# A change to a kernel

A Trainium2 kernel in raw Bass. Each change is traced through the code before it is run; then its result is given, and at the end why.

## The inputs

From the reference program:

~~~python
D_MODEL = 2048
BATCH = 1
SEQ = 256
DEPTH = 2
PLE_DIM = 256
ROPE_THETA = 10000.0
NORM_EPS = 1e-6
Q_BLOCK = 128
NEG = -1e30
FORCE = 1e6
GLA_HEADS = 8
GLA_DK = 64
GLA_DV = 128
GLA_GATE_RANK = 16
GLA_TAU = 16.0
GLA_CHUNK = 64
MLA_HEADS = 8
MLA_Q_RANK = 512
MLA_KV_RANK = 512
MLA_NOPE = 128
MLA_ROPE = 64
MLA_V = 128
NSA_HEADS = 16
NSA_KV_GROUPS = 4
NSA_HPG = NSA_HEADS // NSA_KV_GROUPS
NSA_HEAD_DIM = 128
NSA_CMP_LEN = 32
NSA_CMP_STRIDE = 16
NSA_SEL_LEN = 64
NSA_SEL_TOPK = 16
NSA_WINDOW = 512
NSA_SEL_QCHUNK = 32
FFN_HIDDEN = -(-8 * D_MODEL // (3 * 256)) * 256
AB_SPLITS = (GLA_HEADS * GLA_DK, GLA_HEADS * GLA_DK, GLA_HEADS * GLA_DV, GLA_HEADS * GLA_DV,
             GLA_GATE_RANK, MLA_Q_RANK, MLA_KV_RANK, MLA_ROPE)
AB_IN = sum(AB_SPLITS)
AB_MIX = GLA_HEADS * GLA_DV + MLA_HEADS * MLA_V
NSA_KV_W = NSA_KV_GROUPS * NSA_HEAD_DIM
NSA_SPLITS = (NSA_HEADS * NSA_HEAD_DIM,) + (NSA_KV_W,) * 6 + (3 * NSA_HEADS,)
NSA_IN = sum(NSA_SPLITS)
~~~

The reference program's inputs, by name, type and shape:

~~~text
x: float32 [1, 256, 2048]
p: float32 [2, 1, 256, 256]
positions: int32 [1, 256]
ln_mix_pre: float32 [2, 2048]
ln_mix_post: float32 [2, 2048]
ln_ffn_pre: float32 [2, 2048]
ln_ffn_post: float32 [2, 2048]
ab_w_in: float32 [1, 2048, 4176]
gla_w_alpha_up: float32 [1, 16, 512]
gla_b_alpha: float32 [1, 512]
gla_norm_w: float32 [1, 128]
mla_q_norm_w: float32 [1, 512]
mla_w_uq: float32 [1, 512, 1536]
mla_kv_norm_w: float32 [1, 512]
mla_w_ukv: float32 [1, 512, 2048]
ab_w_out: float32 [1, 2048, 2048]
nsa_w_in: float32 [1, 2048, 5168]
nsa_b_gate: float32 [1, 48]
nsa_cmp_pos: float32 [1, 2, 32, 128]
nsa_cmp_w1: float32 [1, 2, 4096, 128]
nsa_cmp_w2: float32 [1, 2, 128, 128]
nsa_w_out: float32 [1, 2048, 2048]
ffn_w_gate: float32 [2, 2048, 5632]
ffn_w_up: float32 [2, 2048, 5632]
ffn_w_down: float32 [2, 5632, 2048]
ple_w_gate: float32 [2, 2048, 2048]
ple_b_gate: float32 [2, 2048]
ple_w_proj: float32 [2, 256, 2048]
~~~

## The kernel

This version passes the check below. Parts that the changes do not touch are left out, as marked.

~~~python
from contextlib import ExitStack
import numpy as np
import concourse.bass as bass
from concourse import mybir
from concourse.alu_op_type import AluOpType as ALU
F32 = mybir.dt.float32
F32R = mybir.dt.float32r
U32 = mybir.dt.uint32
I32 = mybir.dt.int32
ACT = mybir.ActivationFunctionType
AX = mybir.AxisListType
P = 128
D = 2048
SEQ = 256
NT = SEQ // P
KC = D // P
# ... lines 17 to 21 left out
CMP_LEN, CMP_STRIDE, NCMP = 32, 16, 15
MLA_SCALE = float((128 + 64) ** -0.5)
NSA_SCALE = float(128 ** -0.5)
GELU_C = float(2.0 * np.sqrt(2.0 / np.pi))
# ... lines 26 to 30 left out
PI_IN = 3.1415925
ZC0, ZC1, ZC2, QG, UQN, UQR, UKK, UKV, KG, VG, GG, OUT0 = 0, 1, 2, 3, 4, 6, 7, 9, 11, 12, 14, 16
FFN0 = OUT0 + 6
# ... lines 34 to 40 stand in the diff
GATE = tuple(f + FFN_SLOTS + 2 for f in FFNS)
NSLOTS = GATE[1] + 4
W_GT = 48
W_ZC = 1104 // 3
W_VG = (512 + W_GT) // 2
TQ = {}
# ... lines 47 to 49 left out
    TQ[_name] = _n
# ... lines 51 to 59 left out
def nsa_plan():
# ... lines 61 to 64 left out
    gaps = [(s, j) for s in range(SQ + 1, OUT1 + 2) for j in range(4)][2:]
    assert len(gaps) == NSA_STEPS + 2
    for t, gap in enumerate(gaps):
# ... lines 68 to 95 stand in the diff
    def loop(self, s):
        self.less = 4 * s - BASE[s]
    def __call__(self, s):
# ... lines 99 to 101 left out
    def place(self, s, j):
        return (BASE[s] + j if isinstance(s, int) else j - self.less) % 4
# ... lines 104 to 107 left out
class Steps:
    def __init__(self, eng, sem):
        self.eng, self.sem, self.n, self.i, self.per, self.base = eng, sem, 0, None, 0, 0
    def __call__(self, ins):
        ins.then_inc(self.sem, 1)
        self.n += 1
        self.eng.wait_ge(self.sem, self.n if self.i is None else self.n + self.i * self.per)
# ... lines 115 to 120 left out
def build(nc, T):
    def rows(a):
        return a.rearrange("(c p) n -> p c n", p=P)
    ab_in, ab_out = rows(T["ab_w_in"][0]), rows(T["ab_w_out"][0])
    uq, ukv = rows(T["mla_w_uq"][0]), rows(T["mla_w_ukv"][0])
    nsa_in, nsa_out = rows(T["nsa_w_in"][0]), rows(T["nsa_w_out"][0])
    wg, wu, wd, plg, plp = ([rows(T[n][i]) for i in range(2)] for n in (
        "ffn_w_gate", "ffn_w_up", "ffn_w_down", "ple_w_gate", "ple_w_proj"))
    w1_d = T["nsa_cmp_w1"]
    tok = lambda a: a.rearrange("(m p) d -> p m d", p=P)
    x_d, out_d = tok(T["x"][0]), tok(T["out"][0])
    p_d = [tok(T["p"][i, 0]) for i in range(2)]
    ctx = ExitStack()
    with ctx:
# ... lines 135 to 140 left out
        def sem(name):
            return ctx.enter_context(nc.semaphore(name))
        h = sb("h", [P, NT, D])
# ... lines 144 to 150 stand in the diff
        ident = sb("ident", [P, P])
        cmask = sb("cmask", [P, 3, P])
        lt = sb("lt", [P, P])
# ... lines 154 to 169 left out
        GE = sb("GE", [P, 2, 4, 32])
# ... lines 171 to 178 left out
        def zt(name, off, shape, dt=F32):
            assert off + int(np.prod(shape[1:])) * 4 <= ZS, name
            return nc.alloc_sbuf_tensor_at(name, shape, dt, offset=z0 + off)
# ... lines 182 to 198 left out
        vs, vw = zt("vs", 16384, [P, NT, 512]), zt("vw", 20480, [P, NT, 512])
        kcT, vcT = zt("kcT", 24576, [P, 4, SEQ]), zt("vcT", 28672, [P, 4, SEQ])
        ksT, kwT = zt("ksT", 32768, [P, 4, SEQ]), zt("kwT", 36864, [P, 4, SEQ])
# ... lines 202 to 208 stand in the diff
        PXh, PXl = zt("PXh", 51200, [P, 2, SEQ], F32R), zt("PXl", 53248, [P, 2, SEQ], F32R)
        XA, XB, PX = (XAh, XAl), (XBh, XBl), (PXh, PXl)
        XIN, XMID = (XA, XB), (XB, XA)
        PG = ctx.enter_context(nc.psum_tensor("PG", [P, 2, NT, 512], F32))
        MB = ctx.enter_context(nc.psum_tensor("MB", [P, 4, 512], F32))
# ... lines 214 to 216 left out
        pp_in, wbc_in, out_st = sem("pp_in"), sem("wbc_in"), sem("out_st")
        hi_ready, lo_ready = sem("hi_ready"), sem("lo_ready")
        unit_done, half_done = sem("unit_done"), sem("half_done")
        evac_a, evac_v = sem("evac_a"), sem("evac_v")
        tx_ps, tx_hi, tx_lo = sem("tx_ps"), sem("tx_hi"), sem("tx_lo")
# ... lines 222 to 226 left out
        sq_done = sem("sq_done")
        mul_done = sem("mul_done")
# ... lines 229 to 242 left out
        gb_ps, ge_a, ge_v = sem("gb_ps"), sem("ge_a"), sem("ge_v")
        gt_ps, gt_sb, gu_ps, gd_sb, gs_ok = (sem(n) for n in ("gt_ps", "gt_sb", "gu_ps", "gd_sb", "gs_ok"))
        at_zero, at_ps, at_ok, go_ps, go_sq, go_ok = (sem(n) for n in (
# ... lines 246 to 252 stand in the diff
        qe_ok, qt_ps, qt_sb = sem("qe_ok"), sem("qt_ps"), sem("qt_sb")
        cs_ps, cs_in, cs_e, cs_ok, cp_ps, pct_sb = (sem(n) for n in (
            "cs_ps", "cs_in", "cs_e", "cs_ok", "cp_ps", "pct_sb"))
# ... lines 256 to 259 left out
        def shape_of(s):
            return 4, 512 if not isinstance(s, int) else W_ZC if s <= ZC2 else W_VG if s in (SVW, SGT) else 512
# ... lines 262 to 264 left out
        def _(sp):
# ... lines 266 to 274 left out
            U = Ring()
            def unit(s, j, src, kc, ncol):
                if not (isinstance(s, int) and U(s) + j < 4):
                    sp.wait_ge(lo_ready, U(s) + (j - 3))
                place = U.place(s, j)
                dst = raw[:, place, 0:kc * ncol].rearrange("p (c n) -> p c n", c=kc)
                sp.dma_start(dst, src).then_inc(raw_in[place], 16)
            def k_units(s, w, col, ncol=512, kc=4, c0=0, wrap=KC):
                for j in range(4):
                    c = (c0 + j * kc) % wrap
                    unit(s, j, w[:, c:c + kc, bass.ds(col, ncol)], kc, ncol)
# ... lines 286 to 297 left out
            for n in range(7):
                src = uq[:, :, 512 * n:512 * n + 512] if n < 3 else ukv[:, :, 512 * (n - 3):512 * (n - 3) + 512]
                unit(UQN + n, 0, src, 4, 512)
            for n in range(5):
# ... lines 302 to 309 stand in the diff
                             nsa_out[:, 4 * part:4 * part + 4, 512 * panel:512 * panel + 512], 4, 512)
                    k_units(OUT1 + 3, nsa_out, 1536)
                for i in range(2):
# ... lines 313 to 323 left out
                U.loop(GATE[layer])
                with sp.Fori(0, 4) as i:
                    k_units(i + GATE[layer], plg[layer], i * 512)
# ... lines 327 to 335 stand in the diff
                            k_units(s, nsa_in, 2048 + 512 * kv[s], shape_of(s)[1])
                    U.loop(SQ)
                    with sp.Fori(0, 4) as i:
# ... lines 339 to 342 left out
            for m in range(NT):
                sp.wait_ge(h_ok, 8 + m)
                sp.dma_start(out_d[:, m, 1536:D], h[:, m, 1536:D]).then_inc(out_st, 16)
# ... lines 346 to 390 left out
        def _(pe):
            mm = nc.tensor.matmul
            pstep = Steps(pe, pe_step)
            U = Ring()
# ... lines 395 to 403 left out
            def unit(s, j, X, kc=4, ncol=512, need=None, par=None, pos=None, banks=None, fine=False, mid=None, half=False):
                pe.wait_ge(hi_ready, U(s) + (j + 1))
                par = s % 2 if par is None else par
                pos = j if pos is None else pos
                bank = (lambda m: PG[:, par, m, 0:ncol]) if banks is None else banks
                k = U.place(s, j) % 2
                def product(x, w, c, m):
                    chunk = max(pos, 0) * kc + c
                    return mm(bank(m), X[x][:, chunk, m * P:(m + 1) * P], w[:, k, c * ncol:(c + 1) * ncol],
                              start=x == 0 and w is wh and c == 0 and pos in (0, -1),
                              stop=w is wl and c == kc - 1 and pos in (3, -1))
                for c in range(kc):
                    if need is not None and (c == 0 or fine and c == 2):
                        pe.wait_ge(tx_hi, need - 1 + c // 2 if fine else need)
                    for m in range(NT):
                        last = product(0, wh, c, m)
                if mid and mid[0] == 1:
                    mid[1]()
                if need is not None:
                    pe.wait_ge(tx_lo, need)
                if half:
                    pe.wait_ge(lo_ready, U(s) + (j + 1))
                    for m in range(NT):
                        for x, w in ((1, wh), (0, wl)):
                            for c in range(kc):
                                last = product(x, w, c, m)
                        if m == 0:
                            last.then_inc(half_done, 1)
                else:
                    for x, w in ((1, wh), (0, wl)):
                        if w is wl:
                            pe.wait_ge(lo_ready, U(s) + (j + 1))
                        for c in range(kc):
                            for m in range(NT):
                                last = product(x, w, c, m)
                        if x == 1 and mid and mid[0] == 2:
                            mid[1]()
                last.then_inc(unit_done, 1)
# ... lines 442 to 454 left out
            def banks_free(s):
                if isinstance(s, int) and s < 2:
                    return
                pe.wait_ge(evac_a, s - 1)
                pe.wait_ge(evac_v, s - 1)
# ... lines 460 to 621 left out
            def gap(s, j):
# ... lines 623 to 628 left out
                if (s, j) == (UQR + 2, 0):
# ... lines 630 to 632 left out
                    pe.wait_ge(tx_lo, TQ["gla"])
# ... lines 634 to 638 left out
                if (s, j) in MLA_AT:
                    t = MLA_AT[(s, j)]
                    if t == 0:
                        pe.wait_ge(qrt_sb, 1)
                        pe.wait_ge(evac_a, UKK + 2)
                        pe.wait_ge(evac_v, UKK + 2)
                    if t == 2:
                        pe.wait_ge(evac_a, UKV + 2)
                        pe.wait_ge(evac_v, UKV + 2)
                    mla_step(t)
                if (s, j) in GLA_AT:
# ... lines 650 to 656 stand in the diff
                    layer = PP_AT[(s, j)]
                    pe.wait_ge(pp_in, 16 * layer + 16)
                    transpose_in(lambda c, m: pp[:, m, c * P:(c + 1) * P], 1, TQ[f"p{layer}"], bank0=3 * layer)
                if (s, j) in KT_AT:
                    k = KT_AT[(s, j)]
                    pe.wait_ge(ke_ok, k + 1)
                    if k == 1:
                        pe.wait_ge(evac_a, SVC + 1)
                    if k:
# ... lines 666 to 678 stand in the diff
                        for jj in range(4):
                            last = mm(MB[32 * jj:32 * jj + 32, 1, g * P:(g + 1) * P], GE[:, 1, g, :], w2s[:, 1, :],
# ... lines 681 to 692 left out
            nc.tensor.transpose(MB[:, 2, P:P + 64], vin2[:, :], ident[0:64, 0:64]).then_inc(vt_ps, 1)
            def fresh_in(q, quarter, ready):
                for b in (2 * quarter, 2 * quarter + 1):
                    if q or b >= 4:
                        pe.wait_ge(tx_lo, q + max(b - 3, 0))
# ... lines 698 to 711 left out
            def crossing(pr, X, q, ready, need=None):
# ... lines 713 to 715 left out
                def ready_and_free(b, m):
                    if b in (2, 3):
                        pe.wait_ge(evac_a, pr + 1)
# ... lines 719 to 723 left out
            for s in range(1, OUT0):
                banks_free(s)
                for j in range(units(s)):
# ... lines 727 to 736 left out
                    if (s, j) == (QG, 3):
                        pe.wait_ge(tx_lo, TQ["gla"])
                    gap(s, j)
# ... lines 740 to 753 stand in the diff
                            nsa_guard(OUT1 + panel)
                            banks_free(OUT1 + panel)
                        if (panel, part) == (2, 0):
                            pe.wait_ge(s_read, MLA_STEPS + NSA_STEPS)
                        pe.wait_ge(head_ok, 4 * part + 4)
# ... lines 759 to 766 stand in the diff
                crossing(PROJ[layer][0], XIN[layer], q, updated(20 * layer), need=q)
                U.loop(FFNS[layer])
                for g, n in enumerate(GROUPS):
                    b = ffn_base(layer, g)
                    q0 = TQ[f"hid{layer}"] + 2 * sum(GROUPS[:g])
                    def hid_in(p):
                        pe.wait_ge(evac_v, p * 2 + (b + 2))
# ... lines 774 to 818 left out
                            fresh_in(q, s - GATE[0] - 1, panel_here)
                for s in range(L1 + 1, OUT1):
# ... lines 821 to 839 stand in the diff
            A = nc.scalar.activation
            step = Steps(act, act_step)
            U = Ring()
            def flat(t):
                return t.rearrange("p a t -> p (a t)")
            def split(s, j, w=None):
                w = w or width(s)
                place = U.place(s, j)
                act.wait_ge(raw_in[place], U.landed(s, j))
                if not (isinstance(s, int) and U(s) + j < 2):
                    act.wait_ge(unit_done, U(s) + (j - 1))
                A(wh[:, place % 2, 0:w], raw[:, place, 0:w], ACT.Copy).then_inc(hi_ready, 1)
            def split_in(X, n, q, c0, col=None, b0=0, banks=2, bank0=0):
                for b in range(b0, b0 + n):
                    act.wait_ge(tx_ps, q + (b + 1))
                    src = MB[:, bank0 + b % banks, :]
                    if col is None:
                        A(flat(X[:, bass.ds(c0 + 2 * b, 2), :]), src, ACT.Copy).then_inc(tx_hi, 1)
                    else:
                        for c in range(2):
                            k = 2 * b + c
                            last = A(X[:, c0 + k, :], src[:, c * SEQ:(c + 1) * SEQ], ACT.Copy,
                                     scale=vcol[:, col + k:col + k + 1])
# ... lines 863 to 899 left out
            def nsa_stage(t):
                if t >= 2:
                    act.wait_ge(pv_done, MLA_STEPS + t - 1)
                    A(XMID[1][0][:, t - 2, :], MB[:, 2, 0:SEQ], ACT.Copy).then_inc(o_hi, 1)
                if t in CP_STEP:
                    g = CP_STEP[t]
                    act.wait_ge(cp_ps, g + 1)
                    A(PcT[:, g % 2, :], MB[:, 3, 0:SEQ], ACT.Copy).then_inc(pct_sb, 1)
                if t < NSA_STEPS:
                    exps(MLA_STEPS + t, SP1[t % 2])
                if 1 <= t <= NSA_STEPS:
                    act.wait_ge(pt_done, MLA_STEPS + t)
                    A(PT1[:, :, :], MB[:, 2:4, 0:384], ACT.Copy).then_inc(pt_sb, 1)
            def gla_stage(k):
                if k == 0:
                    act.wait_ge(ga_ps, 1)
                    A(loga[:, :, :], MB[:, 2:4, :], ACT.Copy).then_inc(ga_t, 1)
# ... lines 917 to 919 left out
                if k == 1:
                    act.wait_ge(gb_ps, 1)
                    A(E1[:, :, :], MB[:, 0:2, :], ACT.Exp).then_inc(ge_a, 1)
                    A(kinv[:, :, :], MB[:, 0:2, :], ACT.Exp, scale=-1.0).then_inc(ge_a, 1)
                    A(rt[:, :, :], MB[:, 2:4, :], ACT.Exp).then_inc(ge_a, 1)
                if k == 2:
                    act.wait_ge(gt_ps, 1)
                    A(flat(qdT[:, :, :]), flat(MB[:, 0:2, :]), ACT.Copy)
                    A(flat(kiT[:, :, :]), flat(MB[:, 2:4, :]), ACT.Copy).then_inc(gt_sb, 1)
                if k == 3:
                    act.wait_ge(gu_ps, 1)
# ... lines 931 to 936 stand in the diff
            def evac(s):
                act.wait_ge(unit_done, U.end(s))
                src = PG[:, s % 2, 0, :]
                if s in (ZC0, ZC1, ZC2):
                    if s == ZC0:
                        act.wait_ge(pw_done, 1)
                    scaled(zc[:, 0, W_ZC * s:W_ZC * (s + 1)], src[:, 0:W_ZC], 0)
                elif s in (UQN, UQN + 1, UKK, UKK + 1):
                    t, c = (QnT, 4 * (s - UQN)) if s < UKK else (KnT, 4 * (s - UKK))
                    A(flat(t[:, c:c + 2, :]), src, ACT.Copy).then_inc(evac_a, 1)
                elif s in (GG, GG + 1):
                    act.wait_ge(ge_v, 1)
                    if s == GG + 1:
                        act.wait_ge(evac_v, GG + 1)
                    act.wait_ge(rs_ok, 1)
                    for m in range(NT):
                        last = A(rt[:, m, :], PG[:, s % 2, m, :], ACT.Tanh, scale=rsh[:, 0, m:m + 1])
                    last.then_inc(evac_a, 1)
                elif s in COPY0:
                    t, c = COPY0[s]
                    w = shape_of(s)[1]
                    if s in (UKV, UKV + 1):
                        A(t[:, 0, c:c + w], src[:, 0:w], ACT.Copy).then_inc(evac_a, 1)
                    else:
                        scaled(t[:, 0, c:c + w], src[:, 0:w], 0 if s < L1 else 2)
# ... lines 962 to 971 stand in the diff
                    act.drain().then_inc(evac_a, 1)
                else:
                    act.drain().then_inc(evac_a, 1)
            def at_gap(k):
                if k == (QG, 2):
                    act.wait_ge(tx_ps, TQ["cqkv"] + 1)
# ... lines 978 to 980 left out
                    A(AL[0:16, :], MB[0:16, 2, 0:SEQ], ACT.Copy).then_inc(al_sb, 1)
                if k == (UQR + 2, 0):
# ... lines 983 to 985 left out
                    A(KrZ[0:64, 0, :], MB[0:64, 1, 0:SEQ], ACT.Copy)
                    A(KrZ[64:P, 1, :], MB[64:P, 1, 0:SEQ], ACT.Copy).then_inc(qrt_sb, 1)
                if k in MLA_AT:
# ... lines 989 to 1006 stand in the diff
                    if op == "qt":
                        act.wait_ge(qt_ps, g + 1)
                        A(flat(QT[:, g % 2, :, :]), flat(PG[:, (SQ + g) % 2, :, :]), ACT.Copy).then_inc(qt_sb, 1)
# ... lines 1010 to 1014 left out
                if k == (OUT1 + 1, 3):
                    act.wait_ge(head_ok, NSA_STEPS)
                    act.dma_start(wbc[:, :], T["ln_mix_post"][1:2, :].broadcast_to([P, D])).then_inc(wbc_in, 16)
                    act.dma_start(pp[:, :, :], p_d[1]).then_inc(pp_in, 16)
            def stage(s, j):
                if j == evac_stage(s):
                    evac(s - 1)
                if (s, j) == (ZC1, 1):
                    act.wait_ge(ang_ok, 1)
                    A(sinT[:, :, :], ang[:, :, :], ACT.Sin)
# ... lines 1025 to 1034 stand in the diff
                    (vin[48:64, :], T["ln_ffn_pre"][1].rearrange("(c k) -> c k", k=P)),
                    (vin[64:68, :], T["mla_q_norm_w"][0].rearrange("(c k) -> c k", k=P)),
                    (vin[68:72, :], T["mla_kv_norm_w"][0].rearrange("(c k) -> c k", k=P)),
# ... lines 1038 to 1043 left out
            A(vcol[:, :], MB[:, 2, 0:72], ACT.Copy).then_inc(vt_sb, 1)
            A(posT[:, :], MB[:, 2, P:P + 64], ACT.Copy).then_inc(vt_sb, 1)
            act.wait_ge(vt_sb, 2)
            split_in(XAh, 2, TQ["mix0"], 0, 0, 0, 4)
# ... lines 1048 to 1081 stand in the diff
                    src = PG[:, pr[i] % 2, :, :] if i % 2 else MB[:, 2:4, :]
                    A(PJ[:, :, i * 512:i * 512 + 512], src, ACT.Copy).then_inc(evac_a, 1)
                split(pr[0], 0, 1024)
                s = s0 + 3
                act.wait_ge(half_done, 2 * layer + 1)
                A(rt[:, 0, :], PG[:, s % 2, 0, :], ACT.Square, accum_out=ss[:, 0, 3:4]).then_inc(sq_done, 1)
                act.wait_ge(unit_done, U.end(s))
                A(rt[:, 1, :], PG[:, s % 2, 1, :], ACT.Square, accum_out=ss[:, 1, 3:4]).then_inc(evac_a, 1)
                split(pr[1], 0, 1024)
                act.wait_ge(evac_v, s + 1)
                act.dma_start(wbc[:, :], T["ln_ffn_post"][layer:layer + 1, :].broadcast_to([P, D]))\
                    .then_inc(wbc_in, 16)
# ... lines 1094 to 1097 left out
                for g, n in enumerate(GROUPS):
                    b = ffn_base(layer, g)
                    q0 = TQ[f"hid{layer}"] + 2 * sum(GROUPS[:g])
                    def gate_tanh(s):
                        act.wait_ge(unit_done, U.end(s))
                        act.wait_ge(evac_v, s)
# ... lines 1104 to 1108 left out
                    def down_panel(i, g, d):
# ... lines 1110 to 1115 left out
                        if g == 2:
                            act.wait_ge(add_done, i + (4 * layer + 1))
                            A(rt[:, 0, :], Fm[:, 0, bass.ds(i * 512, 512)], ACT.Square,
                              scale=rsq[:, 1 + 2 * layer, 0:1], accum_out=ss[:, 0, bass.ds(i, 1)]).then_inc(sq_done, 1)
                            act.wait_ge(evac_v, s + 1)
                            A(rt[:, 1, :], Fm[:, 1, bass.ds(i * 512, 512)], ACT.Square,
                              scale=rsq[:, 1 + 2 * layer, 1:2], accum_out=ss[:, 1, bass.ds(i, 1)]).then_inc(sq_done, 1)
# ... lines 1123 to 1207 left out
        def _(v):
            V = nc.vector
            step = Steps(v, dve_step)
            U = Ring()
            def flat(t):
                return t.rearrange("p a t -> p (a t)")
            def split(s, j, w=None):
                v.wait_ge(hi_ready, U(s) + (j + 1))
                w = w or width(s)
                place = U.place(s, j)
                k = place % 2
                V.tensor_tensor(wl[:, k, 0:w], raw[:, place, 0:w], wh[:, k, 0:w].bitcast(F32),
                                ALU.subtract).then_inc(lo_ready, 1)
# ... lines 1221 to 1321 left out
            def nsa_stage(t, meanwhile):
                if t >= 2:
                    v.wait_ge(o_hi, MLA_STEPS + t - 1)
                    hi, lo = XMID[1]
                    V.tensor_tensor(lo[:, t - 2, :], MB[:, 2, 0:SEQ], hi[:, t - 2, :].bitcast(F32),
                                    ALU.subtract).then_inc(head_ok, 1)
                if t < NSA_STEPS:
                    softmax(MLA_STEPS + t, SP1[t % 2], NSA_SCALE,
                            gates[:, :, 3 * t + 1:3 * t + 3], meanwhile).then_inc(p_ok, 1)
# ... lines 1331 to 1386 left out
            def evac(s):
                v.wait_ge(unit_done, U.end(s))
                cur[0] = s
                par = s % 2
# ... lines 1391 to 1412 left out
                elif s in COPY0:
                    t, c = COPY0[s]
                    w = shape_of(s)[1]
                    if s in (UKV, UKV + 1):
                        V.tensor_copy(t[:, 1, c:c + w], src[:, 0:w]).then_inc(evac_v, 1)
                    else:
                        scaled(t[:, 1, c:c + w], src[:, 0:w], 0 if s < L1 else 2)
                elif s == SVC:
                    scaled(KB[:, 1, 1, :], src, 2)
                    v.wait_ge(evac_v, s + 1)
                    v.sem_inc(ke_ok, 1)
                elif s in (SKC, SKS, SKW) or SQ <= s < SQ + 4:
                    if s >= SQ:
# ... lines 1426 to 1428 left out
                        dst, done = (lambda m: zq[:, g % 2, m, :]), qe_ok
                    else:
                        k = {SKC: 0, SKS: 2, SKW: 3}[s]
                        if k >= 2:
                            v.wait_ge(kt_ps, k - 1)
# ... lines 1434 to 1449 stand in the diff
                        V.tensor_scalar(vw[:, m, W_VG:512], PG[:, par, m, 0:512 - W_VG], r, None, ALU.mult)
                        last = V.scalar_tensor_tensor(gates[:, m, :], PG[:, par, m, 512 - W_VG:W_VG], r, gbias[:, :],
                                                      ALU.mult, ALU.add)
                    last.then_inc(evac_v, 1)
# ... lines 1454 to 1506 left out
            def angles():
# ... lines 1508 to 1521 left out
                V.tensor_scalar(kk[:, :, :], kk[:, :, :], TWO_PI / 4, None, ALU.add).then_inc(ang_ok, 1)
            early = set()
            def split_once(s, j):
                if (s, j) not in early:
                    split(s, j)
                    early.add((s, j))
            def at_gap(k):
                if k == (QG, 2):
                    split_in(XB, 4, TQ["cqkv"], 0, 64)
                if k in MLA_AT:
# ... lines 1532 to 1548 stand in the diff
                        r = slice(32 * jj, 32 * jj + 32)
                        last = V.tensor_copy(VB[r, :, jj, :], MB[r, 1, :].rearrange("p (g t) -> p g t", g=4))
                    last.then_inc(c2_v, 1)
                for op, g in NSA_AT.get(k, ()):
                    if op == "cs":
# ... lines 1554 to 1560 stand in the diff
                if (s, j) == (ZC1, 0):
                    norm_stats(0)
# ... lines 1563 to 1571 left out
                if (s, j) == (ZC2, 2):
                    v.wait_ge(evac_a, ZC1 + 1)
                    lowrank_sums(0)
                if (s, j) == (QG, 1):
                    v.wait_ge(evac_a, ZC2 + 1)
                    lowrank_sums(1)
                    V.tensor_scalar(pwi[:, 0:4], pwi[:, 0:4], 1.0 / 512, EPS, ALU.mult, ALU.add).then_inc(pw_req, 1)
# ... lines 1579 to 1581 left out
                    rope_kr()
                if (s, j) == (OUT0, 1):
# ... lines 1584 to 1596 stand in the diff
                        pos = posT[:, c:c + 16].rearrange("p (l g n) -> p l g n", g=1, n=1).broadcast_to([P, 16, 4, 15])
# ... lines 1598 to 1606 stand in the diff
            split(0, 0)
# ... lines 1608 to 1642 stand in the diff
                    V.tensor_tensor(Fm[:, 1, 1536:D], PG[:, s % 2, 1, :], wbc[:, 1536:D], ALU.mult).then_inc(evac_v, 1)
                    split(pr[1], 0, 1024)
                    v.wait_ge(evac_v, s + 1)
                    v.sem_inc(evac_v, 2)
                split(pr[0], 0, 1024)
                v.wait_ge(half_done, 2 * layer + 1)
                v.wait_ge(sq_done, 12 * layer + 4)
                V.tensor_tensor(Fm[:, 0, 1536:D], PG[:, s % 2, 0, :], wbc[:, 1536:D], ALU.mult).then_inc(mul_done, 1)
                v.wait_ge(mul_done, 4 * layer + 4)
                v.wait_ge(evac_a, s + 1)
# ... lines 1653 to 1657 left out
                for g, n in enumerate(GROUPS):
                    b = ffn_base(layer, g)
                    q0 = TQ[f"hid{layer}"] + 2 * sum(GROUPS[:g])
                    def silu(s):
                        v.wait_ge(evac_a, s + 1)
                        V.scalar_tensor_tensor(Eb[:, :, :], Eb[:, :, :], 1.0, PG[:, b % 2, :, :],
                                               ALU.add, ALU.mult).then_inc(evac_v, 1)
# ... lines 1665 to 1831 left out
~~~

## The check

Each version is built for the chip and then run in the instruction-level simulator with its race detector on. The run must end, and the outputs must be finite and agree with the reference within bounds. A version can fail by a data race, a semaphore race, a deadlock, NaN or inf, wrong values, a read of memory that it has not written, or a refusal by the build. The simulator fills memory that was never written with NaN and refuses most reads of bytes that still belong to an earlier tile. The race detector takes semaphore waits and drains, with what follows from them, as order. Queue order serves between TensorE's matmuls and transposes, except in the row-tile case below; on another engine it does not order a compute instruction's write after an earlier compute instruction's read, whatever the distance. It also counts as data races, when nothing orders them, two engines on one PSUM bank and 32-partition quadrant, reads included; two matmuls from different row tiles of one tiling mode into one bank and quadrant; and two Pool instructions in which different Q7 cores both read or both write the same 16 partitions, the cores being counted from each operand's start partition. A wait on an engine's compute instruction covers its earlier compute instructions. Most reads of SBUF or PSUM bytes last written under another tensor's name are refused, padding included.

## Change 1, to the kernel above

~~~diff
--- before.py
+++ after.py
@@ -34,7 +34,7 @@
 GROUPS = (4, 4, 3)
 FFN_SLOTS = sum(2 * n + 4 for n in GROUPS)
 L1 = FFN0 + FFN_SLOTS + 6
-SKC, SVC, SKS, SW1, SKW, SVS, SVW, SGT, SQ, OUT1 = (L1 + i for i in (0, 1, 2, 3, 4, 5, 6, 7, 8, 12))
+SKC, SVC, SKS, SKW, SVS, SVW, SGT, SQ, OUT1 = (L1 + i for i in (0, 1, 2, 3, 4, 5, 6, 7, 11))
 FFN1 = OUT1 + 6
 OUTS, FFNS = (OUT0, OUT1), (FFN0, FFN1)
 PROJ = tuple((f - 2, f - 1, f + FFN_SLOTS, f + FFN_SLOTS + 1) for f in FFNS)
@@ -68,28 +68,29 @@
         plan.setdefault(gap, []).append(("st", t))
     return plan
 NSA_AT = nsa_plan()
-PP_AT = {(OUT0, 2): 0, (OUT1 + 2, 2): 1}
-OUT_UNITS = ((0, 0), (0, 1), (1, 0), (1, 1), (0, 2), (1, 2), (2, 0), (2, 1), (2, 2), (0, 3), (1, 3), (2, 3))
+PP_AT = {(OUT0 + 1, 0): 0, (OUT1 + 2, 2): 1}
+OUT_UNITS = ((0, 0), (0, 1), (1, 0), (1, 1), (0, 2), (1, 2), (2, 0), (2, 1), (2, 2), (1, 3), (0, 3), (2, 3))
+OUT0_UNITS = ((0, 0), (0, 1), (1, 0), (1, 1), (0, 2), (0, 3), (1, 2), (1, 3))
 CP_STEP = {1: 0, 5: 1, 9: 2, 13: 3}
 GLA_AT = {(GG, 1): 0, (GG, 2): 1, (GG, 3): 2, (GG + 1, 0): 3, (GG + 1, 1): 4, (GG + 1, 2): 5}
 KT_AT = {(SKC + 1, 1): 0, (SVC + 1, 1): 1, (SKS + 1, 1): 2, (SKW + 1, 1): 3}
 def units(s):
-    return 1 if UQN <= s < KG or any(s in p for p in PROJ) else 4
+    return 1 if UQN <= s < KG or any(s in p for p in PROJ) else 8 if s == SKW else 4
 BASE = [0]
 for _s in range(NSLOTS):
     BASE.append(BASE[-1] + units(_s))
 def staged(prompt):
     plan = {}
-    for slots in (range(QG, OUT0 + 1), range(L1, OUT1 + 3)):
+    for slots in (range(QG, OUT0 + 2), range(L1, OUT1 + 3)):
         run = [(s, j) for s in slots for j in range(units(s))]
         for x, gap in enumerate(run):
             at = x + (1 if gap[0] in prompt else 2)
             plan.setdefault(run[at] if at < len(run) else (slots[-1], 4), []).append(gap)
     return plan
-STAGED_ACT = staged((QG, GG, GG + 1, OUT0))
-STAGED_DVE = staged((QG, GG, GG + 1, OUT0) + tuple(range(SQ + 1, OUT1 + 3)))
+STAGED_ACT = staged((QG, GG, GG + 1, OUT0, OUT0 + 1))
+STAGED_DVE = staged((QG, GG, GG + 1, OUT0, OUT0 + 1) + tuple(range(SQ + 1, OUT1 + 3)))
 def evac_stage(s):
-    return None if s in (0, L1, OUT1 + 1, OUT1 + 2) else 0 if QG < s <= KG else 1
+    return None if s in (0, OUT0 + 1, L1, OUT1 + 1, OUT1 + 2) else 0 if QG < s <= KG else 1
 class Ring:
     def __init__(self):
         self.less = 0
@@ -144,7 +145,7 @@
         xa0 = at[0]
         XAh, XAl = sb("XAh", [P, KC, SEQ], F32R), sb("XAl", [P, KC, SEQ], F32R)
         XBh, XBl = sb("XBh", [P, KC, SEQ], F32R), sb("XBl", [P, KC, SEQ], F32R)
-        BL = nc.alloc_sbuf_tensor_at("BL", [P, 2, CMP_LEN, 2, 60], F32R, offset=xa0)
+        BL = nc.alloc_sbuf_tensor_at("BL", [P, 2, CMP_LEN, 2, 64], F32R, offset=xa0)
         raw = sb("raw", [P, 4, 2048])
         whl = sb("whl", [P, 2, 2, 2048], F32R)
         wh, wl = whl[:, 0, :, :], whl[:, 1, :, :]
@@ -202,7 +203,8 @@
         BT = zt("BT", 40960, [P, CMP_LEN, 60])
         VB = zt("VB", 24576, [P, 4, 4, P])
         QT = zt("QT", 48640, [P, 2, 4, SEQ])
-        GX, GU = zt("GX", 48640, [60, 2, P]), zt("GU", 49664, [60, 2, P])
+        GC = zt("GC", 48640, [P, 2, 2 * P])
+        GX, GU = zt("GX", 50688, [P, 2, 60]), zt("GU", 51168, [P, 2, 60])
         Fm, PJ = zt("Fm", 0, [P, NT, D]), zt("PJ", 16384, [P, NT, D])
         Eb, Hb = zt("Eb", 32768, [P, NT, 512]), zt("Hb", 36864, [P, NT, 512])
         wbc, pp = zt("wbc", 40960, [P, D]), zt("pp", 49152, [P, NT, PLE])
@@ -246,7 +248,7 @@
             "at_zero", "at_ps", "at_ok", "go_ps", "go_sq", "go_ok"))
         ke_ok, kt_ps, kt_sb = sem("ke_ok"), sem("kt_ps"), sem("kt_sb")
         bt_ok, bh_ok, bl_ok = sem("bt_ok"), sem("bh_ok"), sem("bl_ok")
-        ge_x, ge_e, ge_ok = sem("ge_x"), sem("ge_e"), sem("ge_ok")
+        gc_a, gc_v, ge_x, ge_e = sem("gc_a"), sem("gc_v"), sem("ge_x"), sem("ge_e")
         gl_ps, gl_ok = sem("gl_ps"), sem("gl_ok")
         c2_ps, c2_a, c2_v, vb_zero = sem("c2_ps"), sem("c2_a"), sem("c2_v"), sem("vb_zero")
         gx_e = sem("gx_e")
@@ -302,8 +304,11 @@
                 k_units(KG + n, ab_in, 512 * (n + 1))
             for layer in range(2):
                 if layer == 0:
-                    for n in range(4):
-                        k_units(OUTS[0] + n, ab_out, 512 * n, c0=8)
+                    for n, (panel, part) in enumerate(OUT0_UNITS):
+                        c = (8 + 4 * part) % KC
+                        unit(OUT0 + n // 4, n % 4, ab_out[:, c:c + 4, 512 * panel:512 * panel + 512], 4, 512)
+                    for n in (2, 3):
+                        k_units(OUT0 + n, ab_out, 512 * n, c0=8)
                 else:
                     for n, (panel, part) in enumerate(OUT_UNITS):
                         unit(OUT1 + n // 4, n % 4,
@@ -327,9 +332,11 @@
                 if layer == 0:
                     kv = {SKC: 0, SVC: 1, SKS: 2, SVS: 3, SKW: 4, SVW: 5}
                     for s in range(L1, SQ):
-                        if s == SW1:
+                        if s == SKW:
                             for j in range(4):
-                                unit(s, j, w1_d[j // 2, :, 16 * (j % 2):16 * (j % 2) + 16, :], 16, P)
+                                c = slice(4 * j, 4 * j + 4)
+                                unit(s, 2 * j, nsa_in[:, c, 2048 + 512 * kv[s]:2560 + 512 * kv[s]], 4, 512)
+                                unit(s, 2 * j + 1, w1_d[j // 2, :, 16 * (j % 2):16 * (j % 2) + 16, :], 16, P)
                         elif s == SGT:
                             k_units(s, nsa_in, 4608 + W_VG, W_VG)
                         else:
@@ -650,7 +657,7 @@
                     if GLA_AT[(s, j)] == 0:
                         pe.wait_ge(att_v, MLA_STEPS + 2)
                     gla_gap(GLA_AT[(s, j)])
-                if (s, j) == (OUT0, 1):
+                if (s, j) == (OUT0, 2):
                     pe.wait_ge(go_ok, 1)
                     transpose_in(lambda c, m: gg[:, m, c * P:(c + 1) * P], 4, TQ["gla"], 4)
                 if (s, j) in PP_AT:
@@ -666,13 +673,17 @@
                         pe.wait_ge(kt_sb, k)
                     four_heads(lambda b: MB[:, 2 + b, :], lambda c, m: KB[:, k % 2, m, c * P:(c + 1) * P])\
                         .then_inc(kt_ps, 1)
-                if (s, j) == (SW1 + 1, 2):
-                    pe.wait_ge(ge_ok, 1)
+                if (s, j) == (SVS, 2):
+                    pe.wait_ge(gc_a, 1)
+                    pe.wait_ge(gc_v, 1)
                     pe.wait_ge(tx_lo, TQ["p1"])
                     for kv in range(2):
-                        last = nc.tensor.transpose(MB[:, 0, 64 * kv:64 * kv + 60], GU[:, kv, :], ident[0:60, 0:60])
+                        o = MB[:, 0, 60 * kv:60 * kv + 60]
+                        mm(o, GC[0:60, kv, 0:P], ident[0:60, 0:60], start=True, stop=False)
+                        mm(o, GC[64:124, kv, 0:P], ident[64:124, 64:124], start=False, stop=False)
+                        last = mm(o, GC[0:60, kv, P:2 * P], ident[0:60, 0:60], start=False, stop=True)
                     last.then_inc(gl_ps, 1)
-                if (s, j) == (SW1 + 2, 2):
+                if (s, j) == (SVW, 2):
                     pe.wait_ge(gl_ok, 1)
                     mm(MB[:, 0, 0:P], w2s[:, 0, :], GE[:, 0, :, :].rearrange("p g n -> p (g n)"), start=True, stop=True)
                     for g in range(4):
@@ -740,14 +751,15 @@
             for layer in range(2):
                 s0 = OUTS[layer]
                 if layer == 0:
-                    banks_free(s0)
-                    for j in range(4):
-                        if j == 0:
+                    for n, (panel, part) in enumerate(OUT0_UNITS):
+                        if n == 0:
                             pe.wait_ge(att_v, MLA_STEPS + 2)
-                        if j >= 2:
-                            pe.wait_ge(tx_lo, TQ["gla"] + 2 * j - 2)
-                        unit(s0, j, XB)
-                        gap(s0, j)
+                        if part == 0:
+                            banks_free(OUT0 + panel)
+                        if part >= 2:
+                            pe.wait_ge(tx_lo, TQ["gla"] + 2 * part - 2)
+                        unit(OUT0 + n // 4, n % 4, XB, par=(OUT0 + panel) % 2, pos=part)
+                        gap(OUT0 + n // 4, n % 4)
                 else:
                     for n, (panel, part) in enumerate(OUT_UNITS):
                         if part == 0 and panel < 2:
@@ -759,8 +771,8 @@
                         unit(OUT1 + n // 4, n % 4, XMID[1], par=(OUT1 + panel) % 2, pos=part,
                              banks=None if panel < 2 else lambda m: MB[:, m, :])
                         gap(OUT1 + n // 4, n % 4)
-                for s in range(s0 + 1 + 2 * layer, s0 + 4):
-                    banks_free(s)
+                for s in range(s0 + 2 + layer, s0 + 4):
+                    banks_free(s if layer == 0 else OUT1 + 2)
                     for j in range(4):
                         unit(s, j, XMID[layer], half=(s, j) == (s0 + 3, 3))
                 q = TQ[f"ffn{layer}"]
@@ -821,19 +833,19 @@
                     banks_free(s)
                     nsa_guard(s)
                     for j in range(units(s)):
-                        if s == SW1:
-                            kv, k, buf = j // 2, j % 2, U.place(s, j) % 2
+                        if s == SKW and j % 2:
+                            kv, k, buf = j // 4, j // 2 % 2, U.place(s, j) % 2
                             pe.wait_ge(hi_ready, U(s) + j + 1)
                             pe.wait_ge(lo_ready, U(s) + j + 1)
                             pe.wait_ge(bl_ok, kv + 1)
                             for l in range(16):
-                                for part in range(2):
-                                    last = mm(PG[0:60, s % 2, kv, 0:2 * P], BL[:, kv, 16 * k + l, part, :],
-                                              whl[:, :, buf, l * P:(l + 1) * P],
-                                              start=(k == l == part == 0), stop=(k == part == 1 and l == 15))
+                                last = mm(MB[:, 1, 2 * P * kv:2 * P * kv + 2 * P],
+                                          BL[:, kv, 16 * k + l, :, :].rearrange("p a n -> p (a n)"),
+                                          whl[:, :, buf, l * P:(l + 1) * P],
+                                          start=(kv == k == l == 0), stop=(k == 1 and l == 15), skip_group_check=True)
                             last.then_inc(unit_done, 1)
                         else:
-                            unit(s, j, XIN[1], *shape_of(s))
+                            unit(s, j, XIN[1], *shape_of(s), pos=j // 2 if s == SKW else j)
                         gap(s, j)
         @block.scalar
         def _(act):
@@ -931,6 +943,8 @@
                     A(flat(decs[:, :, :]), MB[:, 0, 384:400], ACT.Exp).then_inc(gd_sb, 1)
                 if k == 5:
                     act.wait_ge(go_ps, 1)
+                    act.dma_start(pp[:, :, :], p_d[0]).then_inc(pp_in, 16)
+                    act.dma_start(wbc[:, :], T["ln_mix_post"][0:1, :].broadcast_to([P, D])).then_inc(wbc_in, 16)
                     for m in range(NT):
                         last = A(AT[m][:, :, :], MB[:, 2 * m:2 * m + 2, :], ACT.Square)
                     last.then_inc(go_sq, 1)
@@ -962,10 +976,6 @@
                 elif s == SVC:
                     act.wait_ge(pw_done, POW.index("mix1") + 1)
                     scaled(KB[:, 1, 0, :], src, 2)
-                elif s == SW1:
-                    act.wait_ge(ge_x, 1)
-                    A(GU[:, :, :], GU[:, :, :], ACT.Tanh, scale=GELU_C / 2).then_inc(ge_e, 1)
-                    act.drain().then_inc(evac_a, 1)
                 elif s == SGT:
                     act.wait_ge(evac_v, SGT + 1)
                     A(gates[:, :, :], gates[:, :, :], ACT.Tanh, scale=0.5).then_inc(gx_e, 1)
@@ -989,18 +999,18 @@
                     mla_stage(MLA_AT[k])
                 if k in GLA_AT:
                     gla_stage(GLA_AT[k])
-                if k == (OUT0, 1):
+                if k == (OUT0, 2):
                     split_in(XBh, 4, TQ["gla"], 8, banks=4)
-                    act.wait_ge(go_ok, 1)
-                    act.dma_start(wbc[:, :], T["ln_mix_post"][0:1, :].broadcast_to([P, D])).then_inc(wbc_in, 16)
-                    act.dma_start(pp[:, :, :], p_d[0]).then_inc(pp_in, 16)
                 if k in PP_AT:
                     split_in(PXh, 1, TQ[f"p{PP_AT[k]}"], 0, bank0=3 * PP_AT[k])
                 if k in KT_AT:
                     n = KT_AT[k]
                     act.wait_ge(kt_ps, n + 1)
                     A(flat((kcT, vcT, ksT, kwT)[n][:, :, :]), flat(MB[:, 2:4, :]), ACT.Copy).then_inc(kt_sb, 1)
-                if k == (SW1 + 2, 2):
+                if k == (SVS, 2):
+                    act.wait_ge(ge_x, 1)
+                    A(GU[:, :, :], GU[:, :, :], ACT.Tanh, scale=GELU_C / 2).then_inc(ge_e, 1)
+                if k == (SVW, 2):
                     act.wait_ge(c2_ps, 1)
                     A(flat(KcT[:, :, :]), MB[:, 0, 0:P], ACT.Copy).then_inc(c2_a, 1)
                 for op, g in NSA_AT.get(k, ()):
@@ -1025,10 +1035,13 @@
                     A(cosT[:, :, :], kk[:, :, :], ACT.Sin).then_inc(trig_ok, 1)
                 for k in STAGED_ACT.get((s, j), ()):
                     at_gap(k)
-                if (s, j) in ((SKC + 1, 3), (SVC + 1, 3)):
-                    n = s - SKC - 1
+                if (s, j) in ((SVC + 1, 0), (SKS + 1, 0)):
+                    n = s - SVC - 1
                     act.wait_ge(bt_ok, n + 1)
-                    A(BL[:, n, :, 0, :], BT[:, :, :], ACT.Copy).then_inc(bh_ok, 1)
+                    A(BL[:, n, :, 0, 0:60], BT[:, :, :], ACT.Copy).then_inc(bh_ok, 1)
+                if (s, j) == (SVS, 0):
+                    act.wait_ge(unit_done, U(SVS))
+                    A(GC[:, 0, :], MB[:, 1, 0:2 * P], ACT.Copy).then_inc(gc_a, 1)
             vins = [(vin[0:16, :], T["ln_mix_pre"][0].rearrange("(c k) -> c k", k=P)),
                     (vin[16:32, :], T["ln_ffn_pre"][0].rearrange("(c k) -> c k", k=P)),
                     (vin[32:48, :], T["ln_mix_pre"][1].rearrange("(c k) -> c k", k=P)),
@@ -1048,34 +1061,37 @@
             split(0, 0)
             fresh_slot(0, XAh, "mix0", 0, first=1)
             norm_sums(0)
-            for s in range(1, OUT0 + 1):
+            for s in range(1, OUT0 + 2):
                 for j in range(units(s)):
                     split(s, j)
                     stage(s, j)
-            stage(OUT0, 4)
+            stage(OUT0 + 1, 4)
             for layer in range(2):
                 s0 = OUTS[layer]
-                def mixer_panel(i, done=None):
+                def mixer_panel(i, done=None, nth=None):
                     s = i + s0
+                    nth = i if nth is None else nth
                     act.wait_ge(unit_done, done or U.end(s))
                     src = MB if layer and i == 2 else PG[:, s % 2, :, :]
                     A(rt[:, 0, :], src[:, 0, :], ACT.Square, accum_out=ss[:, 0, bass.ds(i, 1)]).then_inc(sq_done, 1)
-                    act.wait_ge(mul_done, i + (4 * layer + 1))
+                    act.wait_ge(mul_done, nth + (4 * layer + 1))
                     A(rt[:, 1, :], src[:, 1, :], ACT.Square, accum_out=ss[:, 1, bass.ds(i, 1)]).then_inc(evac_a, 1)
                 U.loop(s0)
                 if layer == 0:
-                    with act.Fori(0, 3) as i:
+                    mixer_panel(0, U(OUT0 + 1) + 2)
+                    for s in (OUT0 + 2, OUT0 + 3):
                         for j in range(4):
-                            split(i + (s0 + 1), j)
+                            split(s, j)
                             if j == 1:
-                                mixer_panel(i)
+                                act.wait_ge(evac_a, s - 1)
+                                mixer_panel(s - OUT0 - 1)
                 else:
-                    mixer_panel(0, U(OUT1 + 2) + 2)
+                    mixer_panel(1, U(OUT1 + 2) + 2, 0)
                     for j in range(4):
                         split(OUT1 + 3, j)
                         if j < 2:
                             act.wait_ge(evac_a, OUT1 + 1 + j)
-                            mixer_panel(1 + j, U(OUT1 + 2) + 3 + j)
+                            mixer_panel(2 * j, U(OUT1 + 2) + 3 + j, 1 + j)
                 pr, f0 = PROJ[layer], FFNS[layer]
                 def proj_panel(i):
                     act.wait_ge(unit_done, U.end(pr[i]))
@@ -1434,16 +1450,6 @@
                         dst, done = (lambda m: KB[:, k % 2, m, :]), ke_ok
                     rope(lambda m: PG[:, par, m, :].rearrange("p (h x e) -> p h x e", x=2, e=64),
                          lambda m: dst(m).rearrange("p (h x e) -> p h x e", x=2, e=64), cosT, sinT, 64, done, evac_v)
-                elif s == SW1:
-                    step(V.tensor_copy(GU[:, :, :], PG[0:60, par, :, P:2 * P]))
-                    V.tensor_tensor(GX[:, :, :], PG[0:60, par, :, 0:P], GU[:, :, :], ALU.add).then_inc(evac_v, 1)
-                    v.wait_ge(evac_v, s + 1)
-                    step(V.tensor_tensor(GU[:, :, :], GX[:, :, :], GX[:, :, :], ALU.mult))
-                    step(V.tensor_scalar(GU[:, :, :], GU[:, :, :], 0.044715, 1.0, ALU.mult, ALU.add))
-                    V.tensor_tensor(GU[:, :, :], GU[:, :, :], GX[:, :, :], ALU.mult).then_inc(ge_x, 1)
-                    v.wait_ge(ge_e, 1)
-                    step(V.tensor_scalar(GU[:, :, :], GU[:, :, :], 1.0, 0.5, ALU.add, ALU.mult))
-                    V.tensor_tensor(GU[:, :, :], GX[:, :, :], GU[:, :, :], ALU.mult).then_inc(ge_ok, 1)
                 elif s == SGT:
                     for m in range(NT):
                         r = rsd[:, 2, m:m + 1]
@@ -1532,17 +1538,23 @@
                     mla_stage(MLA_AT[k])
                 if k in GLA_AT:
                     gla_stage(GLA_AT[k])
-                if k == (OUT0, 1):
+                if k == (OUT0, 2):
                     split_in(XB, 4, TQ["gla"], 8, banks=4)
                 if k in PP_AT:
                     split_in(PX, 1, TQ[f"p{PP_AT[k]}"], 0, bank0=3 * PP_AT[k])
-                if k == (SW1 + 1, 2):
+                if k == (SVS, 2):
                     v.wait_ge(gl_ps, 1)
+                    step(V.tensor_copy(flat(GX[:, :, :]), MB[:, 0, 0:120]))
+                    step(V.tensor_tensor(GU[:, :, :], GX[:, :, :], GX[:, :, :], ALU.mult))
+                    step(V.tensor_scalar(GU[:, :, :], GU[:, :, :], 0.044715, 1.0, ALU.mult, ALU.add))
+                    V.tensor_tensor(GU[:, :, :], GU[:, :, :], GX[:, :, :], ALU.mult).then_inc(ge_x, 1)
+                    v.wait_ge(ge_e, 1)
+                    step(V.tensor_scalar(GU[:, :, :], GU[:, :, :], 1.0, 0.5, ALU.add, ALU.mult))
                     for kv in range(2):
-                        last = V.tensor_copy(GE[:, kv, :, 0:NCMP], MB[:, 0, 64 * kv:64 * kv + 60].rearrange(
-                            "p (g n) -> p g n", g=4))
+                        last = V.tensor_tensor(GE[:, kv, :, 0:NCMP], *(t[:, kv, :].rearrange(
+                            "p (g n) -> p g n", g=4) for t in (GX, GU)), ALU.mult)
                     last.then_inc(gl_ok, 1)
-                if k == (SW1 + 2, 2):
+                if k == (SVW, 2):
                     v.wait_ge(vb_zero, 1)
                     v.wait_ge(c2_ps, 1)
                     for jj in range(4):
@@ -1554,7 +1566,7 @@
                         compressed(g)
                     if op == "st":
                         x = 4 * k[0] + k[1] + 2
-                        nsa_stage(g, lambda: split_once(x // 4, x % 4))
+                        nsa_stage(g, (lambda: evac(SQ + 3)) if k == (SQ + 3, 3) else lambda: split_once(x // 4, x % 4))
             def stage(s, j):
                 if j == evac_stage(s) and s != OUT1:
                     evac(s - 1)
@@ -1584,13 +1596,11 @@
                     gla_out()
                 for k in STAGED_DVE.get((s, j), ()):
                     at_gap(k)
-                if (s, j) == (OUT1, 0):
-                    evac(s - 1)
                 if (s, j) in ((SKC + 1, 3), (SVC + 1, 3)):
                     n = s - SKC - 1
                     v.wait_ge(kt_sb, n + 1)
                     if n:
-                        v.wait_ge(bh_ok, 1)
+                        v.wait_ge(bl_ok, 1)
                     src = (kcT, vcT)[n][:, :, :].rearrange("p g (n l) -> p l g n", l=16)
                     for a in range(2):
                         c = 32 * n + 16 * a
@@ -1598,9 +1608,14 @@
                         last = V.tensor_tensor(BT[:, 16 * a:16 * a + 16, :].rearrange("p l (g n) -> p l g n", g=4),
                                                src[:, :, :, a:a + 15], pos, ALU.add)
                     last.then_inc(bt_ok, 1)
+                if (s, j) == (SVS, 0):
+                    v.wait_ge(unit_done, U(SVS))
+                    v.wait_ge(gc_a, 1)
+                    V.tensor_copy(GC[:, 1, :], MB[:, 1, 2 * P:4 * P]).then_inc(gc_v, 1)
+                if (s, j) in ((SVC + 1, 1), (SKS + 1, 1)):
+                    n = s - SVC - 1
                     v.wait_ge(bh_ok, n + 1)
-                    v.wait_ge(bt_ok, n + 1)
-                    V.tensor_tensor(BL[:, n, :, 1, :], BT[:, :, :], BL[:, n, :, 0, :].bitcast(F32),
+                    V.tensor_tensor(BL[:, n, :, 1, 0:60], BT[:, :, :], BL[:, n, :, 0, 0:60].bitcast(F32),
                                     ALU.subtract).then_inc(bl_ok, 1)
             v.wait_ge(vt_sb, 2)
             split_in(XA, 2, TQ["mix0"], 0, 0, 0, 4)
@@ -1608,35 +1623,37 @@
             for j in range(1, 4):
                 split(0, j)
                 split_in(XA, 2, TQ["mix0"], 0, 0, 2 * j, 4)
-            for s in range(1, OUT0 + 1):
+            for s in range(1, OUT0 + 2):
                 for j in range(units(s)):
                     split(s, j)
                     stage(s, j)
-            stage(OUT0, 4)
+            stage(OUT0 + 1, 4)
             for layer in range(2):
                 s0 = OUTS[layer]
-                def mixer_panel(i, done=None):
+                def mixer_panel(i, done=None, nth=None):
                     s = i + s0
+                    nth = i if nth is None else nth
                     v.wait_ge(unit_done, done or U.end(s))
                     v.wait_ge(wbc_in, 16 * (3 * layer + 1))
                     c = bass.ds(i * 512, 512)
                     src = MB if layer and i == 2 else PG[:, s % 2, :, :]
                     V.tensor_tensor(Fm[:, 1, c], src[:, 1, :], wbc[:, c], ALU.mult).then_inc(mul_done, 1)
-                    v.wait_ge(sq_done, i + (12 * layer + 1))
+                    v.wait_ge(sq_done, nth + (12 * layer + 1))
                     V.tensor_tensor(Fm[:, 0, c], src[:, 0, :], wbc[:, c], ALU.mult).then_inc(evac_v, 1)
                 U.loop(s0)
                 if layer == 0:
-                    with v.Fori(0, 3) as i:
+                    mixer_panel(0, U(OUT0 + 1) + 2)
+                    for s in (OUT0 + 2, OUT0 + 3):
                         for j in range(4):
-                            split(i + (s0 + 1), j)
+                            split(s, j)
                             if j == 1:
-                                mixer_panel(i)
+                                mixer_panel(s - OUT0 - 1)
                 else:
-                    mixer_panel(0, U(OUT1 + 2) + 2)
+                    mixer_panel(1, U(OUT1 + 2) + 2, 0)
                     for j in range(4):
                         split(OUT1 + 3, j)
                         if j < 2:
-                            mixer_panel(1 + j, U(OUT1 + 2) + 3 + j)
+                            mixer_panel(2 * j, U(OUT1 + 2) + 3 + j, 1 + j)
                 pr, f0 = PROJ[layer], FFNS[layer]
                 s = s0 + 3
                 def last_rows():
~~~

### Trace

1. Hunks in order.
- Slots: `SW1` goes, `OUT1 = L1+11`; `units(SKW)` is 8.
- `PP_AT[0]` moves to (OUT0+1,0); `OUT_UNITS` swaps (0,3) and (1,3); new `OUT0_UNITS`; `staged` runs to OUT0+1; `evac_stage(OUT0+1)` is None.
- `BL` last dim 60 to 64, at `xa0`, over XA.
- New `GC` at 48640; `GX` at 50688, `GU` at 51168, now [P,2,60]; new semaphores `gc_a`, `gc_v`; `ge_ok` goes.
- SP: OUT0 units interleaved; w1 units become the odd units of SKW.
- PE: gla transpose at (OUT0,2); three matmuls per kv from `GC` into `MB[:,0]` at (SVS,2); w2 step at (SVW,2); new OUT0 loop; `banks_free(OUT1+2)` for OUT1+3; compression matmuls into `MB[:,1]` with a 128-column stationary operand.
- ACT: `pp`/`wbc` loads move to gla stage 5; Tanh at (SVS,2); `BL` hi copy later; `GC[:,0]` copy; mixer panels reordered.
- DVE: GELU moved; `evac(SQ+3)` moved into `nsa_stage`; `BL` lo write later; `GC[:,1]` copy; mixer panels reordered.

2. Order in time. Layer 0 (OUT0) runs first, then SKC, SVC, SKS, SKW, SVS. With L1 as origin: SKC=0, SVC=1, SKS=2, SKW=3, SVS=4. So `SKC+1`=SVC, `SVC+1`=SKS, `SKS+1`=SKW.

3. Layer 0, PE panels. n=0..7 gives (0,0),(0,1),(1,0),(1,1),(0,2),(0,3),(1,2),(1,3). Panel 0 ends at n=5, the 6th unit: `unit_done` = U(OUT0)+6 = U(OUT0+1)+2, which is the value in `mixer_panel(0, U(OUT0 + 1) + 2)`. Panel 1 ends at U.end(OUT0+1). The gla transpose at gap (OUT0,2) comes before n=4, the first unit with `part >= 2`. ACT stages it promptly at (OUT0,3), after `split(OUT0,3)`, which needs only unit n=1 done. No cycle.

4. Does `banks_free(OUT0+1)` at n=2 get its count? It needs evac of OUT0-1; `evac_stage(OUT0)` is 1, so both engines run it at (OUT0,1). `banks_free(OUT0+2)` needs evac = OUT0+1, given by panel 0. ACT splits up to (OUT0+1,3) first, needing `unit_done` U(OUT0+1)+2, reached without either panel. Panel 1 on ACT waits `evac_a >= OUT0+1`; panel 2 waits OUT0+2. Counts rise by one each; they fit.

5. Moved `pp`, `wbc` loads. The removed block waited `go_ok`; the new place has only `act.wait_ge(go_ps, 1)`. Do bytes 40960..49152 and 49152 onward still hold a layer 0 tensor that is read after `go_ps`? The layer 0 `zt` offsets (lines 182 to 198) and `gla_out` are left out; this stays undecided.

6. Layer 1 panels. Units 9, 10, 11 are (1,3), (0,3), (2,3), with done values U(OUT1+2)+2, +3, +4. The calls are panel 1 (nth 0), panel 0 (nth 1), panel 2 (nth 2): they match. OUT1+3 uses the parity of panel 1, now evacuated first; `banks_free(OUT1+2)` waits evac OUT1+1, the first panel. The chain holds.

7. `BT`/`BL` handover. DVE writes BT(0) at (SVC,3); ACT hi at (SKS,0); DVE lo at (SKS,1), `bl_ok`=1; DVE BT(1) at (SKS,3) waits `bl_ok >= 1`, which follows `bh_ok`. ACT hi(1) at (SKW,0), DVE lo(1) at (SKW,1). PE needs `bl_ok` 1 at j=1,3 and 2 at j=5,7. Both are reachable.

8. Who writes what the compression matmul reads? The writers are `A(BL[:, n, :, 0, 0:60], ...)` and `V.tensor_tensor(BL[:, n, :, 1, 0:60], ...)`. The reader is `BL[:, kv, 16 * k + l, :, :].rearrange("p a n -> p (a n)")`: 128 columns, including 60..63 and 124..127. First trip: SKW j=1, kv=0, k=0, l=0 reads elements 0..127 of each partition; 60..63 are bytes 240..255 from `xa0`.

9. Is there another writer of those columns under the name `BL`? In the passing code the last dim was 60 and both writers covered `:` fully, so no padding existed to clear. The diff adds no memset of `BL`. The bytes were last written as `XAh` (first 16384 bytes) and `XAl`: BL is 2·32·2·64·4 = 32768 bytes, exactly XAh plus XAl. XA was written by `split_in` from mix0 onward. The check states that most reads of bytes last written under another tensor's name are refused, padding included. The garbage would land only in output partitions 60..63 and 124..127, but the refusal concerns the read itself. This fires at the first compression matmul on every schedule.

10. Bank `MB[:,1]` flags. `start` only at kv=k=l=0. The Trainium skill, PSUM — Partial Sum Buffer, states that the first matmul clears the bits of the whole bank over the quadrants written, so kv=1 in columns 256..511 overwrites on first touch. Between j=1 and j=7 the other matmuls go to PG and the KT transposes to `MB[:, 2+b]`. The sums would be right. ACT reads the bank at (SVS,0) after `unit_done` U(SVS), and DVE follows `gc_a`, so the two readers are ordered.

11. `GC`, `GX`, `GU` bytes. GC covers 48640..50688, GX 50688..51168, GU 51168..51648. GU runs 448 bytes into `PXh` at 51200, and GC overlaps `pp` at 49152. Both are rewritten later (pp load after `head_ok`, PXh at (OUT1+2,2)), and their layer 0 readers end before L1. BT ends at 40960+7680 = 48640, clear of GC.

12. The (SVS,2) matmuls. `mm(o, GC[0:60,...], ident[0:60,0:60])` starts at partition 0 and `mm(o, GC[64:124,...], ident[64:124,64:124])` at 64: two row tiles writing the same bank and quadrants of `MB[:,0]`, with no wait between them. The check counts this as a data race. It lies one slot after step 9.

13. Moved `evac(SQ+3)`. It now runs inside `softmax` at gap (SQ+3,3); whether `split_once` was needed there rests on left-out lines.

14. Weighing. Layer 0 closes on the printed lines, except the early loads of step 5, which are possible but unseen. The build could object to a new operand, but no printed rule is broken. The first certain fault is the read of `BL` columns 60..63, still owned by XA, at SKW unit 1. The row-tile race of step 12 comes later. The forecast is a refused read of another tensor's bytes.

Verdict before the run: it reads memory that it has not written, or goes out of bounds (chance of passing: 3 in 100).

### Result

The version read memory that it had not written, or went out of bounds.

~~~text
RuntimeError: Attempt to read data for sbuf tensor BL_54 (id: 11) accessed memory that's potentially conflicting with
  - XAh_50 (line 139, 
~~~

## Trying a fix

Steps 8 and 9 found this fault: BL_54 (id 11) is read in columns 60 to 63, whose bytes still belong to XAh_50. The message is cut at line 139. The row-tile fault of step 12 is mended as well.

~~~diff
--- before.py
+++ after.py
@@ -680,7 +680,7 @@
                     for kv in range(2):
                         o = MB[:, 0, 60 * kv:60 * kv + 60]
-                        mm(o, GC[0:60, kv, 0:P], ident[0:60, 0:60], start=True, stop=False)
-                        mm(o, GC[64:124, kv, 0:P], ident[64:124, 64:124], start=False, stop=False)
-                        last = mm(o, GC[0:60, kv, P:2 * P], ident[0:60, 0:60], start=False, stop=True)
+                        mm(o, GC[:, kv, 0:P], ident[:, 0:60], start=True, stop=False)
+                        mm(o, GC[:, kv, 0:P], ident[:, 64:124], start=False, stop=False)
+                        last = mm(o, GC[:, kv, P:2 * P], ident[:, 0:60], start=False, stop=True)
                     last.then_inc(gl_ps, 1)
                 if (s, j) == (SVW, 2):
@@ -1039,4 +1039,6 @@
                     n = s - SVC - 1
                     act.wait_ge(bt_ok, n + 1)
+                    for part in range(2):
+                        A(BL[:, n, :, part, 60:64], BT[:, :, 0:4], ACT.Copy)
                     A(BL[:, n, :, 0, 0:60], BT[:, :, :], ACT.Copy).then_inc(bh_ok, 1)
                 if (s, j) == (SVS, 0):
~~~

Finite `BT` values fill both paddings before `bh_ok`, and `bl_ok` carries that order to PE. They reach only output rows 60 to 63 and 124 to 127, which the identity columns multiply by zero. Full-height matmuls replace the two row tiles and add the same three terms. No count or space changes. The early `wbc` and `pp` loads of step 5, over left-out tensors, are the main remaining risk. Chance of passing: 77 in 100.

The patched version passed the check.

The pass confirms that `BL` and the `GC` matmuls now satisfy the check; the patched version was not run on a chip. The `BT` copies give the padding an owner and finite bytes, though the old rows 60 to 63 and 124 to 127 were never used; the `GC` hunk changes a real ordering fault. Neither hunk was tested alone. The cost is four small ACT copies, two before each `bh_ok` increment.

## Why change 1 failed

The check's stated rule decides: most reads of bytes last written under another name are refused, padding included, and this matmul's read was. Before the change the last dim was 60 and both writers covered all of it.

Only the checker objects to the padding read: the failing version skipped those output rows with `GC[0:60, ...]` and `GC[64:124, ...]`. The patched `GC[:, kv, 0:P]` reads them, so their bytes must be finite, since zero times NaN is NaN.

The second fault rests on the rule that two row tiles of one tiling mode may not write one bank and quadrant unordered; queue order does not serve there. The Trainium skill, PSUM — Partial Sum Buffer, reports a collision error on trn2 for such writes.

The trace in hindsight. Steps 8 and 9 decided it, by the real cause.

Steps 5 and 13, and the claim in step 11 that layer 0 readers end before L1, rested on left-out lines; step 9 took the placement of `XAh` and `XAl` from the allocation order, and the message confirms `XAh`. The patched version keeps the early `pp`/`wbc` loads, the `GU` overlap with `PXh` and the moved `evac(SQ+3)`, so those doubts close for the simulator. The row-tile race of step 12 was not reached by the failing run, and the patched version no longer has the matmul on `GC[64:124, ...]`.

To carry over. When a tensor placed over another tensor's bytes is padded so that a matmul can take it as one full-width operand, compare the columns its writers cover with the columns the matmul reads, and find the line that writes the padding under the new name before that read.
